# A change to a kernel

A Trainium2 kernel in raw Bass. Each change is traced through the code before it is run; then its result is given, and at the end why.

## The inputs

From the reference program:

~~~python
D_MODEL = 1024
BATCH = 1
SEQ = 512
DEPTH = 2
N_EVEN = (DEPTH + 1) // 2
N_ODD = DEPTH // 2
A_HEADS = 8
HEAD_DIM = 64
A_WIDTH = A_HEADS * HEAD_DIM
ATTN_BLOCK = 128
B_WIDTH = D_MODEL // 2
B_BLOCKS = 8
B_BLOCK_DIM = B_WIDTH // B_BLOCKS
CONV_WIDTH = 4
RG_C = 8.0
IN_AB = 3 * A_WIDTH + A_HEADS + 2 * B_WIDTH
C_WIDTH = 2 * D_MODEL
C_GROUPS = 8
C_GROUP_DIM = C_WIDTH // C_GROUPS
C_CHUNK = 128
MEM_LEN = 256
X_HEADS = 4
X_HEAD_DIM = D_MODEL // X_HEADS
N_GROUPS = 4
EXPERTS_PER_GROUP = 8
N_EXPERTS = N_GROUPS * EXPERTS_PER_GROUP
TOP_K = 2
D_EXPERT = D_MODEL // 2
EPS = 1e-6
kernel_name = "hybrid_fox_rglru_gmlp_hmoe"
~~~

The reference program's inputs, by name, type and shape:

~~~text
x: float32 [1, 512, 1024]
mem: float32 [1, 256, 1024]
norm_mix: float32 [2, 1024]
norm_cross: float32 [2, 1024]
norm_mem: float32 [2, 1024]
norm_ffn: float32 [2, 1024]
ab_w_in: float32 [1, 1024, 2568]
ab_f_bias: float32 [1, 8]
ab_q_gain: float32 [1, 64]
ab_k_gain: float32 [1, 64]
ab_conv_w: float32 [1, 4, 512]
ab_conv_b: float32 [1, 512]
ab_wa: float32 [1, 8, 64, 64]
ab_ba: float32 [1, 512]
ab_wx: float32 [1, 8, 64, 64]
ab_bx: float32 [1, 512]
ab_lambda: float32 [1, 512]
ab_w_out: float32 [1, 1024, 1024]
c_w_in: float32 [1, 1024, 4096]
c_b_in: float32 [1, 4096]
c_v_gain: float32 [1, 2048]
c_w_s: float32 [1, 8, 128, 128]
c_b_s: float32 [1, 8, 128]
c_w_out: float32 [1, 2048, 1024]
x_wq: float32 [2, 1024, 1024]
x_wkv: float32 [2, 1024, 2048]
x_wo: float32 [2, 1024, 1024]
x_q_gain: float32 [2, 256]
x_k_gain: float32 [2, 256]
moe_wg: float32 [2, 1024, 4]
moe_bg: float32 [2, 4]
moe_we: float32 [2, 1024, 32]
moe_be: float32 [2, 32]
moe_w_gate: float32 [2, 32, 1024, 512]
moe_w_up: float32 [2, 32, 1024, 512]
moe_w_down: float32 [2, 32, 512, 1024]
~~~

## The kernel

This version passes the check below. Parts that the changes do not touch are left out, as marked.

~~~python
from contextlib import ExitStack
import concourse.bass as bass
from concourse import mybir
F32 = mybir.dt.float32
F32R = mybir.dt.float32r
U32 = mybir.dt.uint32
I32 = mybir.dt.int32
ACT = mybir.ActivationFunctionType
ALU = mybir.AluOpType
AX = mybir.AxisListType
P = 128
D = 1024
KD = D // P
T = 512
TM = T // P
MEM = 256
MM = MEM // P
LAYERS = 2
EPS = 1e-6
A_HEADS, A_DIM = 8, 64
X_HEADS, X_DIM = 4, 256
A_W = A_HEADS * A_DIM
B_W = 512
CONV = 4
RG_C = 8.0
C_W = 2048
C_GROUPS, C_DIM = 8, 256
GROUPS, PER_GROUP = 4, 8
EXPERTS = GROUPS * PER_GROUP
FE = 512
KF = FE // P
SLOTS = 64
PASSES = T // SLOTS
BIG = 1e30
PAIRS = EXPERTS // 2
BATCHES = PAIRS // 2
STAGES = 6
# ... lines 38 to 43 stand in the diff
STEPS = 4
def dense_plan():
    plan, unit = {}, 0
    for layer in range(LAYERS):
        dense = ([("in", 10), ("out", 4)] if layer % 2 == 0 else [("cin", 16), ("cout", 8)])
        for name, units in dense + [("kv", 6), ("xq", 4), ("kv3", 2), ("xo", 4)]:
            plan[name, layer] = (unit, units)
            unit += units
        plan["moe", layer] = (unit, EXPERTS * 6)
# ... lines 53 to 58 stand in the diff
    if _key[0] != "moe":
        STEP0[_key] = _steps
        _steps += STEPS * _n
def first_step(name, layer, c):
    return STEP0["kv3", layer] if (name, c) == ("kv", 3) else STEP0[name, layer] + 8 * c
def round_plan():
    names = []
    for l in range(LAYERS):
        names += [("nmix", l, m) for m in range(TM)]
        if l % 2 == 0:
            names += [("in", l, c) for c in range(3)] + [("f", l, 0)] + [("in", l, c) for c in (3, 4)]
            names += [("qT", l, 0), ("qT", l, 1), ("kT", l, 0), ("kT", l, 1)]
            names += [("rg", l, 0), ("rg", l, 1)]
            names += [("out", l, 0)]
            names += [("nmem", l, m) for m in range(MM)] + [("out", l, 1)]
        else:
            names += [("cin", l, c) for c in range(4)] + [("cin", l, c) for c in range(4, 8)]
            names += [("mix", l, c) for c in range(4)] + [("cout", l, 0)]
            names += [("nmem", l, m) for m in range(MM)] + [("cout", l, c) for c in range(1, 4)]
        names += [("kv", l, c) for c in range(3)]
# ... lines 79 to 82 left out
        names += [("nffn", l, m) for m in range(TM)] + [("route", l, 0), ("logits", l, 0), ("rank", l, 0)]
# ... lines 84 to 86 left out
PLAIN = {}
for _name in ROUND:
    if _name[0] not in DENSE:
        PLAIN[_name] = len(PLAIN)
NORMS = [(kind, l) for l in range(LAYERS) for kind in ("mix", "mem", "cross", "ffn")]
PACK = {}
# ... lines 93 to 103 left out
def program(nc, A, out):
    ctx = ExitStack()
    with ctx:
        at = [-(-nc.sbuf_base // 32) * 32]
        spot = {}
        def width(shape):
            n = 4
            for s in shape[1:]:
                n *= s
            return n
        def sb(name, shape, dt=F32, over=None, skip=0):
            if over is None:
                off = at[0]
                at[0] += -(-width(shape) // 32) * 32
            else:
                off = spot[over][0] + skip
                assert skip + width(shape) <= spot[over][1], (name, over)
            spot[name] = (off, width(shape))
            return nc.alloc_sbuf_tensor_at(name, shape, dt, offset=off)
        def sem(name):
# ... lines 124 to 135 stand in the diff
        ones = sb("ones", [P, P])
        causal = sb("causal", [P, P])
        iota = sb("iota", [P, SLOTS])
        halfp = sb("halfp", [P, 32])
        onecol = sb("onecol", [P, 1])
        ss = sb("ss", [P, 32])
        rstd = sb("rstd", [P, 32])
        mean = sb("mean", [P, TM])
        rnorm = sb("rnorm", [P, TM])
        rx = sb("rx", [P, TM])
        nmax = sb("nmax", [P, 32])
        rsum = sb("rsum", [P, 32])
        rinv = sb("rinv", [P, 32])
        work = sb("work", [P, 2048])
        extra = sb("extra", [P, 16384])
        small = sb("small", [P, PACKED])
        assert at[0] <= nc.sbuf_usable_end, (at[0], nc.sbuf_usable_end)
        junk = sb("junk", [P, D], over="work")
        prob = sb("prob", [P, 2, 512], over="work")
        sq = sb("sq", [P, 2, 512], over="work", skip=4096)
# ... lines 156 to 170 left out
        E = 1024
        qT = sb("qT", [A_DIM + 1, A_HEADS, T], over="extra", skip=0)
        kT = sb("kT", [A_DIM + 1, A_HEADS, T], over="extra", skip=16 * E)
        v0 = sb("v0", [P, TM, A_W], over="extra", skip=32 * E)
        xbT = sb("xbT", [P, 4, T], over="extra", skip=40 * E)
        gbT = sb("gbT", [P, 4, T], over="extra", skip=48 * E)
        kn = sb("kn", [P, TM, A_W], over="extra", skip=56 * E)
        ptA = [sb(f"ptA{h}", [P, TM, T], over="acts", skip=(8 + 16 * h) * E) for h in range(2)]
        qn = sb("qn", [P, TM, A_W], over="nat")
        xcT = sb("xcT", [P, 4, T], over="gain")
        iT = sb("iT", [P, 4, T], over="nat")
        aT = sb("aT", [P, 4, T], over="gain")
        wblk = sb("wblk", [P, 2, 4, P])
        tanhs = sb("tanhs", [P, 2, T], over="wblk")
        negc = sb("negc", [A_HEADS, T], over="work")
        zf = sb("zf", [A_HEADS, T], over="work", skip=2048)
        ef = sb("ef", [A_HEADS, T], over="work", skip=4096)
        assert at[0] <= nc.sbuf_usable_end, (at[0], nc.sbuf_usable_end)
        v1 = sb("v1", [P, TM, C_W], over="extra", skip=0)
        uT = sb("uT", [P, 16, T], over="extra", skip=32 * E)
        gh = sb("gh", [P, 16, T], F32R, over="acts")
# ... lines 192 to 198 stand in the diff
        mem = sb("mem", [P, MM, D], over="nat")
        mem_junk = sb("mem_junk", [P, D], over="wblk")
        mh = sb("mh", [P, KD, MEM], F32R, over="extra", skip=0)
        ml = sb("ml", [P, KD, MEM], F32R, over="extra", skip=8 * E)
        xkn = sb("xkn", [P, MM, D], over="extra", skip=24 * E)
        xkT = sb("xkT", [P, KD, MEM], over="extra", skip=32 * E)
        xv = sb("xv", [P, MM, D], over="extra", skip=40 * E)
        xqT = sb("xqT", [P, KD, T], over="extra", skip=48 * E)
        xqn = sb("xqn", [P, TM, D], over="extra", skip=16 * E)
        ptX = [sb(f"ptX{h}", [P, MM, T], over="extra", skip=(16 + 4 * h) * E) for h in range(2)]
        lg = sb("lg", [P, TM, 36], over="extra", skip=0)
        gpad = sb("gpad", [P, TM, 8], over="extra", skip=1 * E)
        gm8 = sb("gm8", [P, TM, 8], over="extra", skip=1 * E + 128)
        gi8 = sb("gi8", [P, TM, 8], U32, over="extra", skip=1 * E + 256)
        gif = sb("gif", [P, TM, 1], over="extra", skip=1 * E + 384)
        ge = sb("ge", [P, TM, 4], over="extra", skip=1 * E + 448)
        gee = sb("gee", [P, TM, 4], over="extra", skip=1 * E + 512)
        gw = sb("gw", [P, TM, 1], over="extra", skip=1 * E + 576)
        oh4 = sb("oh4", [P, TM, 4], over="extra", skip=1 * E + 640)
# ... lines 218 to 229 left out
        rt2 = sb("rt2", [P, TM, EXPERTS], over="extra", skip=8 * E)
        tab = sb("tab", [P, EXPERTS, TM, 2], over="extra", skip=9 * E)
        most = sb("most", [P, 1], over="extra", skip=11 * E)
        mosti = sb("mosti", [P, 1], I32, over="extra", skip=11 * E + 64)
        te = sb("te", [P, 2, TM, 2], over="extra", skip=11 * E + 128)
        tew = sb("tew", [P, 2, TM, 2], F32R, over="extra", skip=11 * E + 192)
        xg = sb("xg", [P, 2, KD, 4 * SLOTS], over="extra", skip=12 * E)
        yh = sb("yh", [P, D], F32R, over="acts", skip=0)
        yl = sb("yl", [P, D], F32R, over="acts", skip=4 * E)
        selT = sb("selT", [P, 2, T], F32R, over="acts", skip=8 * E)
        oh = sb("oh", [P, 2, TM, 4 * SLOTS], F32R, over="acts", skip=12 * E)
        sg = sb("sg", [P, FE], over="acts", skip=20 * E)
        hh = sb("hh", [P, FE], over="acts", skip=22 * E)
        hT = sb("hT", [P, KF, 2 * SLOTS], over="acts", skip=24 * E)
        tabw = sb("tabw", [P, EXPERTS, TM, 2], F32R, over="extra", skip=28 * E)
        wcol = sb("wcol", [P, 1], over="acts", skip=26 * E)
        iotac = sb("iotac", [P, SLOTS], over="extra", skip=30 * E)
        lgT = sb("lgT", [GROUPS + EXPERTS, T], over="extra", skip=12 * E)
        xn = sb("xn", [P, TM, D], over="extra", skip=32 * E)
# ... lines 249 to 255 stand in the diff
        stage_used = sem("stage_used")
        consts_ready = sem("consts_ready")
        params = sem("params_loaded")
        x_loaded = [sem(f"x_loaded{m}") for m in range(TM)]
        gain_loaded = [sem("gain_loaded0"), sem("gain_loaded1")]
        squares = sem("squares")
        norm_rstd = sem("norm_rstd")
        var_ready, rstd_ready = sem("var_ready"), sem("rstd_ready")
        nat_ready = sem("nat_ready")
        hi_ready = sem("hi_ready")
        sq_ready, sq_used = sem("sq_ready"), sem("sq_used")
        heads_ready = sem("heads_ready")
        res_added = sem("res_added")
        out_stored = sem("out_stored")
        S = {n: sem(n) for n in (
            "small_loaded0 small_loaded1 small_loaded2 small_hi small_lo "
            "f_z f_e f_ln negc_ready c_row v_ready xb_ready sp_e sp_ln xc_ready rg_sig rg_l rg_exp rg_var "
            "rg_sqrt rec_ready rec_hi rec_lo gate_ready "
            "s_done mx_done p_done pn_done pt_done pt_copied o_done o_hi o_copied "
            "mem_loaded v_pre v_out vbias_loaded bs_loaded v_scaled ws_loaded ws_masked ws_turned wsT_ready gt_ready gt_hi gt_lo "
            "g_sub g_exp e_sub e_exp cnt_ready tab_ready "
            "xn_hi xn_lo tabw_ready oh_ready x_gathered xg_ready sel_done selT_ready slot_w wcol_ready silu_done "
            "h_ready hT_done hT_ready yh_ready y_split mixed y_added"
        ).split()}
        over_full = [sem(f"over_full{l}") for l in range(LAYERS)]
        over_step = [sem(f"over_step{l}") for l in range(LAYERS)]
        chain, achain, pchain = sem("dve_chain"), sem("act_chain"), sem("pool_chain")
        settled = sem("settled")
# ... lines 284 to 295 left out
            w, col = {"in": (A["ab_w_in"][0], IN_COL[c % 5]),
                      "out": (A["ab_w_out"][0], 512 * c),
                      "cin": (A["c_w_in"][0], 512 * ((c + 4) % 8)),
                      "kv": (A["x_wkv"][l], 512 * c),
                      "kv3": (A["x_wkv"][l], 512 * 3),
                      "xq": (A["x_wq"][l], 512 * c),
                      "xo": (A["x_wo"][l], 512 * c)}[name]
            return kcols(w, col, 512)[:, 4 * (u % 2):4 * (u % 2) + 4], 512
        def row_bcast(v, n):
            return v.rearrange("(a n) -> a n", a=1).to_broadcast([P, n])
        def expert_unit(l, q, j):
            stage, p = divmod(j, 2)
            if stage < 4:
                w = A["moe_w_gate" if stage < 2 else "moe_w_up"]
                src = w[l][bass.ds(q * 2 + p, 1)].rearrange("a (p k) f -> p (a k) f", p=P)
                return src[:, 4 * (stage % 2):4 * (stage % 2) + 4], 512
            src = A["moe_w_down"][l][bass.ds(q * 2 + p, 1)].rearrange("a (p k) f -> p (a k) f", p=P)
            return src[:, 2 * (stage - 4):2 * (stage - 4) + 2], 1024
        def units_before(unit):
# ... lines 315 to 321 stand in the diff
            if not isinstance(n, int) or n > 0:
                eng.wait_ge(s, n)
        def nats_upto(kind, l):
            done = NORMS[:NORMS.index((kind, l)) + 1]
            return sum(MM if k == "mem" else TM for k, _ in done)
        def settle(eng):
            eng.sem_inc(settled, 1)
        def round_done(eng, name):
            if name[0] in DENSE:
                eng.wait_ge(w_used, first_step(*name) + 8)
            else:
                eng.wait_ge(acc_done, PLAIN[name] + 1)
            return 4 * (ROUND[name] % 2)
        def took(name):
            return taken[ROUND[name] % 2]
        def wait_taken(eng, name):
            eng.wait_ge(taken[ROUND[name] % 2], ROUND[name] // 2 + 1)
        def all_taken(eng, next_name):
            r = ROUND[next_name] if next_name in ROUND else len(ROUND)
            eng.wait_ge(taken[0], (r + 1) // 2)
            eng.wait_ge(taken[1], r // 2)
        def split_hi(act, pos, upto):
# ... lines 344 to 350 stand in the diff
            return max(pos, upto)
        def split_lo(dve, pos, upto):
            for t in range(pos, upto):
                unit, s = unit_of_step(t)
                dve.wait_ge(wh_ready, t + 1)
                dve.tensor_tensor(wl[:, t % STAGE, :], ring[:, unit % RING, 512 * s:512 * (s + 1)],
                                  wh[:, t % STAGE, :].bitcast(F32), ALU.subtract).then_inc(wl_ready, 1)
            return max(pos, upto)
        def unit_of_step(t):
            for key, t0 in STEP0.items():
                if t0 <= t < t0 + STEPS * PLAN[key][1]:
                    return PLAN[key][0] + (t - t0) // STEPS, (t - t0) % STEPS
            raise AssertionError(t)
        N_STEPS = _steps
        items_a = [(h, i) for h in range(A_HEADS) for i in range(TM)]
        items_x = [(h, i) for h in range(X_HEADS) for i in range(TM)]
        SCORES, T_BANK, O_BANK = 3, 3, 5
        SHAPE = {"a": (1, 2, 2), "x": (2, 1, 1)}
        PT = {"a": ptA, "x": ptX}
        HEAD0 = {("a", 0): 0, ("x", 0): A_HEADS, ("x", 1): A_HEADS + X_HEADS}
        GROUP0 = {("a", 0): 0, ("x", 0): A_HEADS // 2, ("x", 1): A_HEADS // 2 + X_HEADS}
        ATT0 = {}
        n_att = 0
        for l in range(LAYERS):
            if l % 2 == 0:
                ATT0["a", l] = n_att
                n_att += len(items_a)
            ATT0["x", l] = n_att
            n_att += len(items_x)
        @block.sync
# ... lines 381 to 406 stand in the diff
                    with sp.Fori(1, PASSES) as c:
                        with sp.If(n > c * SLOTS):
                            sp.wait_ge(stage_used, STAGES * PAIRS * (l + 1))
                            with sp.Fori(0, PAIRS) as e:
                                for part, k in enumerate((0, 10, 12)):
                                    sp.wait_ge(over_step[l], c * (OVER * PAIRS) + e * OVER + (1 - OVER * PAIRS + k))
                                    for j in range(4):
                                        src, cols = expert_unit(l, e, 4 * part + j)
                                        sp.dma_start(slot(u0 + j, cols), src).then_inc(over_full[l], 16)
                            sp.wait_ge(over_step[l], c * (OVER * PAIRS) + 1)
                            settle(sp)
                        sp.nop()
                sp.nop()
            sp.wait_ge(out_stored, 16 * TM)
        @block.tensor
        def _(pe):
            pe.wait_ge(consts_ready, 1)
            def begin(name):
                r = ROUND[name]
                after(pe, taken[r % 2], r // 2)
                return 4 * (r % 2)
            def dense(name, l, c, hi, lo, cols=512, flip=False, rows=TM, ready=None):
                b = begin((name, l, c))
                per = 512 // cols
                for s in range(8):
                    t = first_step(name, l, c) + s
                    pe.wait_ge(wl_ready, t + 1)
                    for kk in range(per):
# ... lines 435 to 437 left out
                        for m in range(rows):
                            for i, (w, a) in enumerate(((wh, hi), (wl, hi), (wh, lo))):
                                flags = dict(start=(k == 0 and i == 0), stop=(k == 8 * per - 1 and i == 2))
                                if flip:
                                    mm = pe.matmul(ps[:, b + m, 0:T], w[:, t % STAGE, m * P:(m + 1) * P],
                                                   a[:, k, :], **flags)
                                else:
                                    mm = pe.matmul(ps[:, b + m, 0:cols], a[:, k, m * P:(m + 1) * P],
                                                   w[:, t % STAGE, kk * cols:(kk + 1) * cols], **flags)
                    mm.then_inc(w_used, 1)
            nats = [0]
            def norm_T(kind, l, tiles):
                for m in tiles:
# ... lines 451 to 453 left out
                    for k in range(KD):
                        mm = pe.transpose(ps[:, b + k // 4, (k % 4) * P:(k % 4 + 1) * P],
                                          xn[:, m, k * P:(k + 1) * P] if kind == "nffn"
                                          else nat[:, m % 2, k * P:(k + 1) * P], ident[:, :])
                    mm.then_inc(acc_done, 1)
# ... lines 459 to 461 left out
            def thin(name, l, which):
# ... lines 463 to 468 left out
                mm.then_inc(acc_done, 1)
            def attention(kind, l, items, nk_of, score, head_values, next_name):
# ... lines 471 to 473 left out
                def scores(n):
                    if n >= SCORES:
                        pe.wait_ge(S["p_done"], n0 + n - SCORES + 1)
                    score(*items[n], n % SCORES).then_inc(S["s_done"], 1)
                def transposes(n):
                    h, i = items[n]
# ... lines 480 to 494 left out
                for n in range(len(items)):
                    if n + SCORES - 1 < len(items):
# ... lines 497 to 500 left out
                values(len(items) // TM - 1)
                pe.wait_ge(S["o_copied"], g0 + len(items) // TM // heads)
            def fox(l):
                for c in range(3):
                    dense("in", l, c, ah, al)
                thin("f", l, 0)
                for c in (3, 4):
                    dense("in", l, c, ah, al, flip=True)
                for name, src, n in (("qT", qn, 1), ("kT", kn, 2)):
                    pe.wait_ge(heads_ready, n)
                    for r in range(2):
                        b = begin((name, l, r))
                        for j in range(4):
                            h = 4 * r + j
                            for m in range(TM):
                                mm = pe.transpose(ps[0:A_DIM, b + j, m * P:(m + 1) * P],
                                                  src[:, m, h * A_DIM:(h + 1) * A_DIM], ident[:, :])
                        mm.then_inc(acc_done, 1)
                pe.wait_ge(S["xc_ready"], 1)
                for g in range(2):
# ... lines 521 to 523 left out
                    mm.then_inc(acc_done, 1)
# ... lines 525 to 537 left out
                dense("out", l, 0, ah, al, ready=lambda k: after(pe, S["rec_lo"], k - 3))
                norm_T("nmem", l, range(MM))
                dense("out", l, 1, ah, al)
            def gmlp(l):
                for c in range(4):
                    dense("cin", l, c, ah, al)
                for c in range(4, 8):
                    dense("cin", l, c, ah, al, flip=True)
                pe.wait_ge(S["v_scaled"], TM)
                pe.wait_ge(S["wsT_ready"], 1)
                for r in range(4):
# ... lines 549 to 554 left out
                    mm.then_inc(acc_done, 1)
                for c in range(4):
                    dense("cout", l, c, gh, gl, cols=256,
# ... lines 558 to 560 left out
            def cross(l):
                split_written("nmem", l, MM)
                for c in range(3):
                    dense("kv", l, c, mh, ml, rows=MM)
# ... lines 565 to 567 left out
                for r in range(2):
# ... lines 569 to 573 left out
                    mm.then_inc(acc_done, 1)
                split_written("ncross", l, TM)
                for c in range(2):
                    dense("xq", l, c, ah, al)
                dense("kv", l, 3, mh, ml, rows=MM)
                for r in range(2):
# ... lines 580 to 585 left out
                    mm.then_inc(acc_done, 1)
# ... lines 587 to 599 left out
                for c in range(2):
                    dense("xo", l, c, ah, al)
# ... lines 602 to 630 left out
                                       start=(k == 0), stop=(k == KD - 1))
                return mm
            def hidden_T():
                for k in range(KF):
                    mm = pe.transpose(ps[:, TURN, k * P:(k + 1) * P], hh[:, k * P:(k + 1) * P], ident[:, :])
                return mm
            def down(part, w):
                for k in range(2 * part, 2 * part + 2):
                    for half in range(2):
                        for p in range(2):
                            mm = pe.matmul(ps[p * SLOTS:(p + 1) * SLOTS, Y + half, :],
                                           hT[:, k, p * SLOTS:(p + 1) * SLOTS], w(p)[:, k % 2, 512 * half:512 * (half + 1)],
                                           start=(k == 0), stop=(k == KF - 1))
                return mm
            def experts(l):
                u0 = PLAN["moe", l][0]
                q0, b0 = PAIRS * l, BATCHES * l
                all_taken(pe, ("nmix", l + 1, 0))
                def unit(q, stage, p):
                    return u0 + 2 * STAGES * q + 2 * stage + p
# ... lines 651 to 657 stand in the diff
                        pe.wait_ge(S["oh_ready"], b0 + b + 1)
                    if bank == GATHER:
                        after(pe, S["xg_ready"], 4 * (b0 + b) + block)
                    gather(b, bank, block).then_inc(S["x_gathered"], 1)
                def do_weights(q):
                    if q == 0:
                        pe.wait_ge(S["tabw_ready"], l + 1)
                    pe.wait_ge(S["oh_ready"], b0 + q // 2 + 1)
                    after(pe, S["h_ready"], q0 + q)
                    slot_weights(q // 2, q % 2, lambda m: tabw[:, 2 * q:2 * q + 2, m, :]).then_inc(S["slot_w"], 1)
                def do_slots(q):
                    pe.wait_ge(S["oh_ready"], b0 + q // 2 + 1)
                    after(pe, S["y_added"], 4 * (q0 + q - 1))
                    if q == 1 and l + 1 < LAYERS:
                        pe.wait_ge(S["wsT_ready"], 1)
                    slots_T(q // 2, q % 2).then_inc(S["sel_done"], 1)
                def do_mix(q, m, bank):
                    if m == 0:
                        pe.wait_ge(S["y_split"], q0 + q + 1)
                        pe.wait_ge(S["selT_ready"], q0 + min(q + 2, PAIRS))
# ... lines 678 to 684 left out
                def do_hidden(q, bank, part):
# ... lines 686 to 689 left out
                    elif part == 0:
# ... lines 691 to 693 left out
                    hidden_in(bank, q // 2, q % 2, part, w).then_inc(stage_used, 1)
                def do_down(q, part):
                    if part == 0:
                        pe.wait_ge(S["hT_ready"], q0 + q + 1)
                        after(pe, S["y_added"], 4 * (q0 + q))
                    down(part, loaded(q, 4 + part)).then_inc(stage_used, 1)
                def pair(q):
                    b = q // 2
                    more = b + 1 < BATCHES
                    do_hidden(q, GATE, 0)
                    if q:
                        do_mix(q - 1, 0, MIX)
                        do_mix(q - 1, 1, Y)
                    else:
                        do_gather(0, 3, Y + 1)
                        do_slots(0)
                        do_weights(0)
                    do_hidden(q, GATE, 1)
                    do_hidden(q, UP, 0)
# ... lines 713 to 718 stand in the diff
                        pe.wait_ge(S["xg_ready"], 4 * b0 + 4)
                        for g in range(C_GROUPS):
                            mm = pe.transpose(ps[:, MIX + g // 4, (g % 4) * P:(g % 4 + 1) * P], wsn[:, g, :], ident[:, :])
# ... lines 722 to 728 stand in the diff
                    if q + 1 < PAIRS:
                        do_weights(q + 1)
# ... lines 731 to 738 stand in the diff
                do_gather(0, 2, MIX + 1)
                for q in range(PAIRS - 1):
                    pair(q)
                pe.wait_ge(S["tab_ready"], l + 1)
                n = pe.value_load(mosti[0:1, 0:1], min_val=0, max_val=T)
                pair(PAIRS - 1)
                for m, bank in enumerate((MIX, Y, GATE, MIX)):
                    if m == 3:
                        pe.wait_ge(S["y_added"], 4 * (q0 + PAIRS - 1) + 1)
                    do_mix_last(m, bank)
                pe.wait_ge(S["y_added"], TM * PAIRS * (l + 1))
                with pe.If(n > SLOTS):
                    with pe.Fori(1, PASSES) as c:
                        with pe.If(n > c * SLOTS):
                            with pe.Fori(0, PAIRS) as e:
                                at_ = lambda k: c * (OVER * PAIRS) + e * OVER + (1 - OVER * PAIRS + k)
                                def fetched(part):
                                    pe.wait_ge(over_full[l], c * (192 * PAIRS) + e * 192 + (64 * (part + 1) - 192 * PAIRS))
                                pe.wait_ge(over_step[l], at_(3))
# ... lines 758 to 769 left out
                                hidden_in(GATE, 0, 0, 0, lambda p: slot(u0 + p, 512))
                                hidden_in(GATE, 0, 0, 1, lambda p: slot(u0 + 2 + p, 512)).then_inc(over_step[l], 1)
                                pe.wait_ge(over_step[l], at_(11))
                                fetched(1)
                                hidden_in(UP, 0, 0, 0, lambda p: slot(u0 + p, 512))
                                hidden_in(UP, 0, 0, 1, lambda p: slot(u0 + 2 + p, 512)).then_inc(over_step[l], 1)
# ... lines 776 to 779 left out
                                down(0, lambda p: slot(u0 + p, 1024))
                                down(1, lambda p: slot(u0 + 2 + p, 1024)).then_inc(over_step[l], 1)
# ... lines 782 to 788 left out
            for l in range(LAYERS):
# ... lines 790 to 793 left out
                norm_T("nffn", l, range(TM))
                split_written("nffn", l, TM)
                thin("route", l, l + 1)
                wait_taken(pe, ("route", l, 0))
# ... lines 798 to 800 left out
                mm.then_inc(acc_done, 1)
# ... lines 802 to 811 left out
                mm.then_inc(acc_done, 1)
                experts(l)
        @block.scalar
        def _(act):
# ... lines 816 to 827 left out
            def split_next():
                pos[0] = split_hi(act, pos[0], min(pos[0] + STAGE, N_STEPS))
            nsq = [0]
            def tile_square(src, m, throwaway):
                after(act, squares, nsq[0])
                nsq[0] += 1
                act.activation(throwaway[:, :], src[:, m, :], ACT.Square, scale=float(D) ** -0.5,
# ... lines 835 to 841 left out
            def tile_hi(name, dst, m, kts, k0=0):
                b = round_done(act, name)
                src = ps[:, b:b + -(-kts // 4), :].rearrange("p a (k n) -> p (a k) n", n=P)
                act.activation(dst[:, k0:k0 + kts, m * P:(m + 1) * P], src, ACT.Copy).then_inc(hi_ready, 1)
# ... lines 846 to 864 left out
            def copy_out(name, dst, tiles, func=ACT.Copy, bias=None):
                b = round_done(act, name)
                for m in tiles:
                    kw = {} if bias is None else dict(bias=bias(m))
# ... lines 869 to 871 left out
            def attention(kind, l, items, nk_of, hooks):
# ... lines 873 to 875 left out
                def exps(n):
                    h, i = items[n]
# ... lines 878 to 883 left out
                def copies(n):
                    h, i = items[n]
# ... lines 886 to 897 left out
                for n in range(len(items)):
                    if n + 1 < len(items):
# ... lines 900 to 905 left out
                output_hi(len(items) // TM // heads - 1)
# ... lines 907 to 1021 left out
            def experts(l):
                q0, b0 = PAIRS * l, BATCHES * l
                for m in range(TM):
                    act.activation(xnh[:, m, :], xn[:, m, :], ACT.Copy).then_inc(S["xn_hi"], 1)
                b = round_done(act, ("route", l, 0))
                act.activation(lgT[:, :], ps[0:GROUPS + EXPERTS, b, :], ACT.Copy).then_inc(took(("route", l, 0)), 1)
                act.wait_ge(S["g_sub"], l + 1)
                act.activation(gee[:, :, :], ge[:, :, :], ACT.Exp).then_inc(S["g_exp"], 1)
                act.wait_ge(S["e_sub"], l + 1)
                act.activation(ex[:, :, :], ed[:, :, :], ACT.Exp).then_inc(S["e_exp"], 1)
                def gathered(b, block, bank):
                    act.wait_ge(S["x_gathered"], 4 * (b0 + b) + block + 1)
                    act.activation(xg[:, b % 2, 2 * block:2 * block + 2, :],
                                   ps[:, bank, :].rearrange("p (k n) -> p k n", n=4 * SLOTS), ACT.Copy)\
                       .then_inc(S["xg_ready"], 1)
                def pair(q):
                    b = q // 2
                    more = b + 1 < BATCHES
                    if q == 0:
                        gathered(0, 3, Y + 1)
# ... lines 1042 to 1061 stand in the diff
                for q in range(PAIRS - 1):
                    pair(q)
                act.wait_ge(S["tab_ready"], l + 1)
                n = act.value_load(mosti[0:1, 0:1], min_val=0, max_val=T)
                pair(PAIRS - 1)
                with act.If(n > SLOTS):
                    with act.Fori(1, PASSES) as c:
                        with act.If(n > c * SLOTS):
                            with act.Fori(0, PAIRS) as e:
                                at_ = lambda k: c * (OVER * PAIRS) + e * OVER + (1 - OVER * PAIRS + k)
                                act.wait_ge(over_step[l], at_(4))
                                act.activation(xg[:, 0, :, 0:P],
                                               ps[:, MIX:MIX + 2, :].rearrange("p a (k n) -> p (a k) n", n=P), ACT.Copy)\
                                   .then_inc(over_step[l], 1)
                                act.wait_ge(over_step[l], at_(10))
                                silu().then_inc(over_step[l], 1)
                                act.wait_ge(over_step[l], at_(14))
                                hidden_copy().then_inc(over_step[l], 1)
                                act.wait_ge(over_step[l], at_(16))
                                results_hi().then_inc(over_step[l], 1)
# ... lines 1082 to 1085 left out
            for l in range(LAYERS):
# ... lines 1087 to 1097 left out
                norm("nffn", l, lambda m: x_square(2 * l + 1, m))
# ... lines 1099 to 1104 left out
        def _(dve):
# ... lines 1106 to 1117 left out
            def split_next():
                pos[0] = split_lo(dve, pos[0], min(pos[0] + STAGE, N_STEPS))
            rstds, sqs = [0], [0]
            def scale(kind, l, m, src):
# ... lines 1122 to 1130 left out
                out_ = {"nffn": xn, "nmem": mem}.get(kind)
                to, of, by = nat[:, m % 2, :] if out_ is None else out_[:, m, :], src[:, m, :], gain[:, n % 2, :]
                if kind == "nffn":
# ... lines 1134 to 1150 left out
            def tile_lo(name, hi, lo, m, kts):
# ... lines 1152 to 1154 left out
                src = ps[:, b:b + -(-kts // 4), :].rearrange("p a (k n) -> p (a k) n", n=P)
                dve.tensor_tensor(lo[:, 0:kts, m * P:(m + 1) * P], src,
# ... lines 1157 to 1177 left out
            def residual(name, cols, last):
                b = round_done(dve, name)
                c = name[2]
                for m in range(TM):
                    xs = x[:, m, c * cols:(c + 1) * cols]
                    ins = dve.tensor_tensor(xs, ps[:, b + m, 0:cols], xs, ALU.add)
                    if last:
                        ins.then_inc(res_added, 1)
                if last:
# ... lines 1187 to 1189 left out
            def attention(kind, l, items, nk_of, hooks):
                n0, g0 = ATT0[kind, l], GROUP0[kind, l]
                o_banks, o_buffers, heads = SHAPE[kind]
                def maxima(n):
                    w = nk_of(items[n][1]) * P
# ... lines 1195 to 1197 left out
                def normalise(n):
                    w = nk_of(items[n][1]) * P
# ... lines 1200 to 1211 left out
                for n in range(len(items)):
                    normalise(n)
                    if n + SCORES - 1 < len(items):
# ... lines 1215 to 1219 left out
                output_lo(len(items) // TM // heads - 1)
            def fox(l):
# ... lines 1222 to 1238 left out
                for dst, src in ((ef[:, :], zf[:, :]), (spl[:, :], lam[:, :])):
                    link(dve.tensor_scalar(dst, src, -1.0, None, ALU.mult))
                    dve.tensor_tensor(dst, dst, src, ALU.min).then_inc(S["f_z"], 1)
# ... lines 1242 to 1372 left out
            def cross(l):
                last = ("out", l, 1, 512) if l % 2 == 0 else ("cout", l, 3, 256)
                args = (MM, 2, X_DIM)
                xkh = lambda c: lambda: head_scales(("kv", l, c), *args, lambda m: xkn[:, m, 512 * c:512 * (c + 1)])
                split(("kv", l), 0, {3: lambda: residual(last[:3], last[3], True)})
# ... lines 1378 to 1401 left out
            def route(l):
# ... lines 1403 to 1476 left out
            def xn_los(l):
                all_taken(dve, ("route", l, 0))
# ... lines 1479 to 1481 left out
                ins.then_inc(S["xn_lo"], 1)
# ... lines 1483 to 1565 left out
            for l in range(LAYERS):
# ... lines 1567 to 1572 left out
                norm("nffn", l)
                xn_los(l)
                route(l)
                experts(l)
        @block.gpsimd
        def _(pool):
# ... lines 1579 to 1624 left out
            for l in range(LAYERS):
# ... lines 1626 to 1632 left out
                else:
                    round_done(pool, ("nmix", l, TM - 1))
                    pool.dma_start(vbias[:, :], row_bcast(A["c_b_in"][0, C_W:2 * C_W], C_W)).then_inc(S["vbias_loaded"], 16)
                    pool.dma_start(bs[:, :, :], A["c_b_s"][0].rearrange("(a g) t -> a g t", a=1)
                                   .to_broadcast([P, C_GROUPS, P])).then_inc(S["bs_loaded"], 16)
                    power(TM)
                    pool.wait_ge(S["v_pre"], 4 * TM)
                pool.dma_start(mem[:, :, :], mem_in).then_inc(S["mem_loaded"], 16)
                load_gain("mem", l)
                load_gain("cross", l)
                norm_power(MM)
                if l % 2:
                    for kt in range(16):
                        pool.wait_ge(S["gt_hi"], kt + 1)
                        pool.tensor_tensor(gl[:, kt, :], gt[:, kt % 2, :], gh[:, kt, :].bitcast(F32),
                                           ALU.subtract).then_inc(S["gt_lo"], 1)
                norm_power(TM)
                load_gain("ffn", l)
                power(2 * MM)
                power(2 * MM)
                power(2 * TM)
                power(2 * TM)
                pool.wait_ge(S["o_copied"], GROUP0["x", l] + X_HEADS)
                pool.dma_start(wsmall[:, :, 0:GROUPS], A["moe_wg"][l].rearrange("(p k) n -> p k n", p=P))\
                    .then_inc(S[f"small_loaded{l + 1}"], 16)
                pool.dma_start(wsmall[:, :, GROUPS:36], A["moe_we"][l].rearrange("(p k) n -> p k n", p=P))\
                    .then_inc(S[f"small_loaded{l + 1}"], 16)
# ... lines 1660 to 1665 stand in the diff
                                       pattern=[[0, C_GROUPS], [-1, P]], channel_multiplier=1).then_inc(S["ws_masked"], 1)
_BIG = ["x", "mem", "norm_mix", "norm_cross", "norm_mem", "norm_ffn", "ab_w_in", "ab_w_out", "c_w_in", "c_b_in",
        "c_w_s", "c_b_s", "c_w_out", "x_wq", "x_wkv", "x_wo", "moe_wg", "moe_we", "moe_w_gate", "moe_w_up", "moe_w_down"]
def layout(inputs):
    import numpy as np
    a = {n: np.asarray(inputs[n]) for n in inputs}
    arrays = {n: np.ascontiguousarray(a[n]) for n in _BIG}
    packed = np.zeros((P, PACKED), np.float32)
    def put(name, value):
        lo, n, parts, _ = PACK[name]
        packed[0:parts, lo:lo + n] = value
    cols = lambda v: v.reshape(-1, P).T
    put("fbias", a["ab_f_bias"][0][:, None])
    put("qg", a["ab_q_gain"][0][:, None])
    put("kg", a["ab_k_gain"][0][:, None])
    put("convw", a["ab_conv_w"][0].reshape(CONV, 4, P).transpose(2, 1, 0).reshape(P, 4 * CONV))
    for name, key in (("convb", "ab_conv_b"), ("bab", "ab_ba"), ("bxb", "ab_bx"), ("lam", "ab_lambda"),
                      ("vg", "c_v_gain")):
        put(name, cols(a[key][0]))
    put("ub", cols(a["c_b_in"][0, 0:C_W]))
    for name, key in (("xqg", "x_q_gain"), ("xkg", "x_k_gain"), ("gcol", "norm_ffn")):
        put(name, np.concatenate([cols(a[key][l]) for l in range(LAYERS)], axis=1))
# ... lines 1688 to 1696 left out
def kernel(**inputs):
# ... lines 1698 to 1701 left out
    aps = {n: nc.dram_tensor(f"in_{n}", v.shape, F32, kind="ExternalInput").ap() for n, v in arrays.items()}
    out = nc.dram_tensor("out_x", (1, T, D), F32, kind="ExternalOutput").ap()
    program(nc, aps, out)
    r = _run(nc, [{f"in_{n}": v for n, v in arrays.items()}], core_ids=[0])
    return r.results[0]["out_x"]
~~~

## The check

Each version is built for the chip and then run in the instruction-level simulator with its race detector on. The run must end, and the outputs must be finite and agree with the reference within bounds. A version can fail by a data race, a semaphore race, a deadlock, NaN or inf, wrong values, a read of memory that it has not written, or a refusal by the build. The simulator fills memory that was never written with NaN and refuses most reads of bytes that still belong to an earlier tile.

## Change 1, to the kernel above

~~~diff
--- before.py
+++ after.py
@@ -38,6 +38,7 @@
 OVER = 26
 GATE, UP, TURN, Y, GATHER, MIX, SEL = 0, 1, 2, 3, 5, 6, 6
 RING = 6
+MOE_RING = 8
 UNIT = 2048
 STAGE = 3
 THIN = (KD - 1) * (GROUPS + EXPERTS) + P
@@ -53,6 +54,21 @@
         unit += EXPERTS * 6
     return plan
 PLAN = dense_plan()
+def ring_plan():
+    where, nth, last, prev, loads = {}, {}, {}, {}, [0] * MOE_RING
+    for (name, _), (u0, n) in PLAN.items():
+        if name == "moe":
+            last.pop(RING, None)
+            last.pop(RING + 1, None)
+        for unit in range(u0, u0 + n):
+            s = unit % RING
+            if name == "moe":
+                s = (unit - u0) % MOE_RING
+                s = (u0 + s) % RING if s < RING else s
+            loads[s] += 1
+            where[unit], nth[unit], prev[unit], last[s] = s, loads[s], last.get(s), unit
+    return where, nth, prev
+SLOT, NTH_LOAD, USED_BY = ring_plan()
 STEP0 = {}
 _steps = 0
 for _key, (_u, _n) in PLAN.items():
@@ -124,12 +140,15 @@
             return ctx.enter_context(nc.semaphore(name))
         x = sb("x", [P, TM, D])
         ring = sb("ring", [P, RING, UNIT])
-        wh = sb("wh", [P, STAGE, 512], F32R)
-        wl = sb("wl", [P, STAGE, 512], F32R)
+        split_buf = sb("split_buf", [P, 2 * STAGE * 512])
+        wh = sb("wh", [P, STAGE, 512], F32R, over="split_buf")
+        wl = sb("wl", [P, STAGE, 512], F32R, over="split_buf", skip=STAGE * 2048)
+        slot6 = sb("slot6", [P, UNIT], over="split_buf")
         acts = sb("acts", [P, 8192])
         ah = sb("ah", [P, KD, T], F32R, over="acts")
         al = sb("al", [P, KD, T], F32R, over="acts", skip=16384)
         nat = sb("nat", [P, 2, D])
+        slot7 = sb("slot7", [P, UNIT], over="nat")
         gain = sb("gain", [P, 2, D])
         ident = sb("ident", [P, P])
         before = sb("before", [P, P])
@@ -192,7 +211,7 @@
         gl = sb("gl", [P, 16, T], F32R, over="extra", skip=32 * E)
         vbias = sb("vbias", [P, 2048], over="nat")
         wsT = sb("wsT", [P, C_GROUPS, P], over="wblk")
-        wsn = sb("wsn", [P, C_GROUPS, P], over="nat", skip=4 * E)
+        wsn = sb("wsn", [P, C_GROUPS, P], over="acts", skip=28 * E)
         bs = sb("bs", [P, C_GROUPS, P], over="work", skip=4096)
         gt = sb("gt", [P, 2, T], over="work")
         vjunk = sb("vjunk", [P, T], over="extra", skip=36 * E)
@@ -249,7 +268,7 @@
         xnl = sb("xnl", [P, TM, D], F32R, over="extra", skip=32 * E)
         xnh = sb("xnh", [P, TM, D], F32R, over="extra", skip=48 * E)
         ps = ctx.enter_context(nc.psum_tensor("ps", [P, 8, 512], F32))
-        ring_full = [sem(f"ring_full{i}") for i in range(RING)]
+        ring_full = [sem(f"ring_full{i}") for i in range(MOE_RING)]
         wh_ready, wl_ready, w_used = sem("wh_ready"), sem("wl_ready"), sem("w_used")
         acc_done = sem("acc_done")
         taken = [sem("taken0"), sem("taken1")]
@@ -315,7 +334,9 @@
             dense = sum(min(max(unit - u, 0), n) for (name, _), (u, n) in PLAN.items() if name != "moe")
             return dense, unit - dense
         def slot(unit, cols):
-            return ring[:, unit % RING, :].rearrange("p (k n) -> p k n", n=cols)
+            s = SLOT[unit]
+            mine = ring[:, s, :] if s < RING else (slot6, slot7)[s - RING][:, :]
+            return mine.rearrange("p (k n) -> p k n", n=cols)
         def thin_view(w):
             return w[:, 0:KD * 36].rearrange("p (k n) -> p k n", n=36)
         def after(eng, s, n):
@@ -344,7 +365,7 @@
             for t in range(pos, upto):
                 unit, s = unit_of_step(t)
                 if s == 0:
-                    act.wait_ge(ring_full[unit % RING], 16 * (unit // RING + 1))
+                    act.wait_ge(ring_full[SLOT[unit]], 16 * NTH_LOAD[unit])
                 after(act, w_used, t - STAGE + 1)
                 act.activation(wh[:, t % STAGE, :], ring[:, unit % RING, 512 * s:512 * (s + 1)],
                                ACT.Copy).then_inc(wh_ready, 1)
@@ -381,26 +402,31 @@
         def _(sp):
             for m in range(TM):
                 sp.dma_start(x[:, m, :], x_in[:, m, :]).then_inc(x_loaded[m], 16)
-            def free_slot(unit):
-                if unit >= RING:
-                    dense, moe = units_before(unit - RING + 1)
-                    if dense > units_before(unit - RING)[0]:
+            def free_slot(unit, l):
+                user = USED_BY[unit]
+                if user is not None:
+                    dense, moe = units_before(user + 1)
+                    if dense > units_before(user)[0]:
                         sp.wait_ge(wl_ready, STEPS * dense)
                     else:
                         sp.wait_ge(stage_used, (moe + 1) // 2)
+                elif SLOT[unit] == RING:
+                    sp.wait_ge(w_used, STEPS * units_before(unit)[0])
+                elif SLOT[unit] == RING + 1:
+                    sp.wait_ge(acc_done, PLAIN["nffn", l, TM - 1] + 1)
             for (name, l), (u0, n) in PLAN.items():
                 if name != "moe":
                     for u in range(u0, u0 + n):
-                        free_slot(u)
+                        free_slot(u, l)
                         src, cols = dense_unit(name, l, u - u0)
-                        sp.dma_start(slot(u, cols), src).then_inc(ring_full[u % RING], 16)
+                        sp.dma_start(slot(u, cols), src).then_inc(ring_full[SLOT[u]], 16)
                     continue
                 for q in range(PAIRS):
                     for j in range(2 * STAGES):
                         u = u0 + 2 * STAGES * q + j
-                        free_slot(u)
+                        free_slot(u, l)
                         src, cols = expert_unit(l, q, j)
-                        sp.dma_start(slot(u, cols), src).then_inc(ring_full[u % RING], 16)
+                        sp.dma_start(slot(u, cols), src).then_inc(ring_full[SLOT[u]], 16)
                 sp.wait_ge(S["tab_ready"], l + 1)
                 n = sp.value_load(mosti[0:1, 0:1], min_val=0, max_val=T)
                 with sp.If(n > SLOTS):
@@ -651,7 +677,7 @@
                 def loaded(q, stage):
                     for p in range(2):
                         u = unit(q, stage, p)
-                        pe.wait_ge(ring_full[u % RING], 16 * (u // RING + 1))
+                        pe.wait_ge(ring_full[SLOT[u]], 16 * NTH_LOAD[u])
                     return lambda p: slot(unit(q, stage, p), 512 if stage < 4 else 1024)
                 def do_gather(b, block, bank):
                     if block == 0:
@@ -713,6 +739,8 @@
                     if q:
                         do_mix(q - 1, 2, MIX)
                         do_mix(q - 1, 3, Y)
+                    if more:
+                        do_gather(b + 1, 2 * (q % 2), GATHER)
                     if q == 0 and l + 1 < LAYERS:
                         pe.wait_ge(S["selT_ready"], q0 + 1)
                         pe.wait_ge(S["ws_masked"], 1)
@@ -722,7 +750,7 @@
                         mm.then_inc(S["ws_turned"], 1)
                     do_hidden(q, UP, 1)
                     if more:
-                        do_gather(b + 1, 2 * (q % 2), GATHER)
+                        do_gather(b + 1, 2 * (q % 2) + 1, GATHER)
                     pe.wait_ge(S["h_ready"], q0 + q + 1)
                     after(pe, S["hT_ready"], q0 + q)
                     hidden_T().then_inc(S["hT_done"], 1)
@@ -731,8 +759,6 @@
                         do_slots(q + 1)
                     do_down(q, 0)
                     do_down(q, 1)
-                    if more:
-                        do_gather(b + 1, 2 * (q % 2) + 1, GATHER)
                 pe.wait_ge(S["xn_lo"], l + 1)
                 do_gather(0, 0, GATHER)
                 do_gather(0, 1, Y)
@@ -1042,20 +1068,20 @@
                     act.wait_ge(stage_used, STAGES * (q0 + q) + 2)
                     after(act, S["h_ready"], q0 + q)
                     silu().then_inc(S["silu_done"], 1)
+                    if more:
+                        gathered(b + 1, 2 * (q % 2), GATHER)
                     if q == 0 and l + 1 < LAYERS:
                         act.wait_ge(S["ws_turned"], 1)
                         act.activation(wsT[:, :, :], ps[:, MIX:MIX + 2, :].rearrange("p a (g n) -> p (a g) n", n=P),
                                        ACT.Copy).then_inc(S["wsT_ready"], 1)
-                    if more:
-                        gathered(b + 1, 2 * (q % 2), GATHER)
                     act.wait_ge(S["hT_done"], q0 + q + 1)
                     after(act, stage_used, STAGES * (q0 + q))
                     hidden_copy().then_inc(S["hT_ready"], 1)
+                    if more:
+                        gathered(b + 1, 2 * (q % 2) + 1, GATHER)
                     act.wait_ge(stage_used, STAGES * (q0 + q + 1))
                     after(act, S["mixed"], 4 * (q0 + q))
                     results_hi().then_inc(S["yh_ready"], 1)
-                    if more:
-                        gathered(b + 1, 2 * (q % 2) + 1, GATHER)
                 gathered(0, 0, GATHER)
                 gathered(0, 1, Y)
                 gathered(0, 2, MIX + 1)
@@ -1660,6 +1686,7 @@
                 norm_power(TM)
                 if l + 1 < LAYERS:
                     load_gain("mix", l + 1)
+                    wait_taken(pool, ("route", l, 0))
                     pool.dma_start(wsn[:, :, :], A["c_w_s"][0].rearrange("g t s -> t g s")).then_inc(S["ws_loaded"], 16)
                     pool.wait_ge(S["ws_loaded"], 16)
                     pool.affine_select(out=wsn[:, :, :], in_=wsn[:, :, :], compare_op=ALU.is_ge, fill=0.0, base=0,
~~~

### Trace

1. Hunks in order.
   - `MOE_RING = 8` and `ring_plan` give every unit a slot, a load count and a previous user.
   - `split_buf` carries `wh` and `wl`. `slot6` aliases `split_buf` and `slot7` aliases `nat`.
   - `wsn` moves from `nat` to `acts` at 28E.
   - `ring_full` grows to 8 semaphores.
   - `slot` selects through `SLOT`, and the ACT split waits on `NTH_LOAD`.
   - `free_slot` gains waits on `w_used` and `acc_done`, and PE `loaded` uses the new counts.
   - PE moves both gathers of a pair earlier in bank 5, and ACT moves the matching `gathered` calls.
   - Pool waits for `taken` of route before loading `wsn`.

2. The plan with numbers. Layer 0 dense has 10+4+6+4+2+4 = 30 units, so moe 0 is 30..221. Layer 1 dense has 40, units 222..261, and moe 1 starts at 262. With 30 % 6 = 0, moe 0 index i takes slot i % 8. With 262 % 6 = 4, the first six of moe 1 take slots 4,5,0,1,2,3, then 6 and 7. Dense units stay at `unit % RING`, which agrees with the ACT and DVE reads of `ring[:, unit % RING, ...]`.

3. Do the ring waits free the right user?
   - Unit 30, slot 0: the previous user is 24, so the wait is `wl_ready` 100, the end of unit 24's subtract.
   - Unit 38 (i=8): the user is 30, moe = 1, so `stage_used` 1, which is stage 0's matmuls.
   - Unit 222: the user is i=184, moe = 185, so `stage_used` 93, covering stage index 92.
   - Unit 270 (moe 1, i=8): the user is 262, moe = 193, so 97.
   - The last unit of moe 1, i=191 in slot 7, has user i=183: moe = 376, so 188, exactly index 187.

   Each reload follows a consumer that had waited for the earlier full count, so no two loads of one slot share a semaphore in flight. The Trainium skill's DMA page names that hazard, and it is avoided here.

4. `slot6` bytes. `split_buf` is 2·3·512·4 = 12288 bytes, the same as the two old buffers. `slot6` takes 8192, which is all of `wh` and the first 2048 of `wl`. Could its first load hit live split data? `last.pop(RING, None)` makes the user None, and SP runs `sp.wait_ge(w_used, STEPS * units_before(unit)[0])`: 120 for unit 36 and 280 for unit 268. `mm.then_inc(w_used, 1)` comes once per step, so every dense matmul of the layer has finished. The ACT write and the DVE read of `wh` precede it through `wh_ready` and `wl_ready`.

5. The way back: can ACT write `wh` for layer 1 while PE reads i=190? A split of unit 222 needs its `ring_full`, which SP issues only after all of moe 0, so ACT cannot sit in that split ahead of its experts work. The last ACT pair waits `stage_used, STAGES * (q0 + q + 1)` = 96, so PE's last read of `slot6` is finished. DVE's `wl` writes follow `wh_ready`.

6. `slot7` over `nat`, 8192 bytes, whole. The wait is `acc_done` past ("nffn", l, 3). For nffn, PE transposes `xn[:, m, ...]` and DVE's destination is `xn`, so `nat` was last needed by ncross and earlier aliases (`mem`, `qn`, `iT`, `vbias`), all upstream of those transposes. After moe 0 the next writer is the nmix scale. It needs x after the final `y_added`, hence after `mixed` on PE, which is issued after pair 15's downs. Pool's `vbias` load waits for the last nmix round. Lines 156 to 170 are left out; no printed alias of `nat` is live during moe.

7. Can SP block itself? At unit 36 it waits for dense matmuls whose loads it has already issued. At unit 37 it waits for nffn transposes, which need none of the later loads. Overflow uses `slot(u0 + j)` for j 0..3: slots 0..3 in layer 0 and 4,5,0,1 in layer 1, all in the ring.

8. `wsn` at `acts` 28E is 8·128·4 = 4096 bytes, ending at 32768, the exact end of `acts`. In moe, `hT` ends at 26E and `wcol` sits at 26E, so nothing printed overlaps. `al` does cover 28E..32E. Is its last reader done? Route thin reads `ah` and `al`, and `wait_taken(pool, ("route", l, 0))` passes only after ACT's `lgT` copy, which waited for route's `acc_done`. That closes the overwrite. The later overwrite of `al` by layer 1 nmix comes after PE's transposes by the y chain. Route needs no Pool work printed after this wait, so no cycle appears.

9. PE gather order, pair 0. Gather(1,0) stands after UP part 0 and waits `xg_ready` 4, met by the four prologue copies. Next come the ws transposes in banks 6 and 7, then UP part 1, then gather(1,1), which waits `xg_ready` 5. ACT after silu(0), which needs only the two GATE stages, runs `gathered(1, 0)`, giving 5, then the ws copy, hidden copy, `gathered(1,1)`, results. PE's `hidden_T` needs h, from silu and UP1, both reachable. Down needs `hT_ready`, which ACT gives before waiting on `stage_used` 6.

10. Middle pair q=5: gathers (3,2) and (3,3) wait 14 and 15. ACT supplied 14 in pair 4 after the hidden copy, and 15 comes directly after silu(5). The last pairs 14 and 15 have `more` false and skip both on both engines. Order within `x_gathered` and `xg_ready` stays monotone.

11. Does ACT overwrite `xg[:, (b+1) % 2]` while batch b-1 is still read? silu(q) with q = 2b waits `stage_used` 6(q0+q)+2, so pair 2b-1 is fully past. Bank 5 is guarded by `xg_ready` before each gather. `do_weights` and `do_slots` formerly ran with gather data pending in bank 5, as they do now.

12. The remaining question is `oh_ready`. Gather(b+1,0) now waits `oh_ready` b0+b+2 before UP part 1, where before it waited after it. If DVE built that one-hot only after h(2b), which needs UP1, PE and DVE would wait on each other. DVE's experts lines (1483 to 1565) are left out, so the order there is not shown. The buffer `oh[:, (b+1) % 2]` is free once pair 2b-1's slots and weights are made, during pair 2b-2, so an earlier build is possible. The printed lines show no cycle.

13. Weighing. Slot counts, aliases, bank 5 and the `wsn` move all close on printed waits, and no operand changes its legality. The riskiest new access is the `slot6` DMA over `wh` and `wl`, closed by the `w_used` wait. The one open place is where DVE builds the next one-hot; a deadlock there ranks first among failures. The forecast is a pass.

Verdict before the run: it passes the check (chance of passing: 77 in 100).

### Result

The version passed the check.

## Why change 1 passed

A near version failed with a data race:

~~~text
RaceCondition: Single-core race (core 0)
WRITE(wsn_110) without proper synchronization with prior op READ(al_57) which is PE instruction #1781, but this WRITE is only synchronized with PE instructions through #1760. The current op is SDMA packets on SWDGE queue 0 (qPoolDynamic) engines 0,1,2,3,4,5,6,7,8,9,10,11,12,13,14,15 (#11 on engine 0).
Prior Instruction I-3396 :  PE Matmult out=[dt.float32@ps_set:[[4096, 128], [1, 512]]] in=[dt.float32r@al_57_set+3072:[[4096, 128], [1, 512]], dt.float32r@whs_85_set+216:[[380, 128], [1, 128]]] start_tensor_calc=False stop_tensor_calc=False tile_size=(128, 128) tile_position=(0, 0) 
[cut]
~~~

From that version to this one:

~~~diff
--- before.py
+++ after.py
@@ -1687,5 +1687,5 @@
                 if l + 1 < LAYERS:
                     load_gain("mix", l + 1)
-                    pool.wait_ge(S["xn_lo"], l + 1)
+                    wait_taken(pool, ("route", l, 0))
                     pool.dma_start(wsn[:, :, :], A["c_w_s"][0].rearrange("g t s -> t g s")).then_inc(S["ws_loaded"], 16)
                     pool.wait_ge(S["ws_loaded"], 16)
~~~

The easiest place to break is the new home of `wsn`: `over="acts", skip=28 * E`, bytes 28672 to 32768. `al` starts at byte 16384 of `acts` and gives each k 2048 bytes, so `wsn` lies exactly on `al[:, 6:8]`. The route product still reads those columns.

The line that keeps it right is `wait_taken(pool, ("route", l, 0))`. ACT raises that semaphore on the `lgT` copy, which follows `round_done(act, ("route", l, 0))`. That in turn waits for the `acc_done` increment on route's last matmul. The Trainium skill states that matmuls complete in program order, so every route read of `al` is over before the Pool queue issues the load.

The near version waited for `S["xn_lo"]`, which DVE raises after `all_taken(dve, ("route", l, 0))`. That call covers only the rounds before route. The message shows the consequence: WRITE(wsn_110) is ordered with PE only through #1760, while #1781 still reads `al_57_set+3072`. Element 3072 is 6·512, the k = 6 column where `wsn` begins, and the `whs` operand marks it as the thin product: its row of 380 elements is `THIN`, 7·36 + 128, and its offset 216 is 6·36.

The deciding rule comes from the code, and the message confirms it: a reuse must be ordered behind the old tile's last reader. The first loads into the other new aliases, `slot6` and `slot7`, close on the `w_used` and `acc_done` waits in `free_slot`; the way back to `wh`, `wl` and `nat` rests on the waits of steps 5 and 6.

On a chip. No chip run of this version is shown, and a pass in the simulator leaves that open.

The trace in hindsight. The forecast was right. Step 8 decided it: it found that `al` covers 28E to 32E and closed the overlap through `wait_taken` and ACT's `lgT` copy. The near run failed on exactly that pair.

Step 9 is false in "met by the four prologue copies": three `gathered` calls stand in ACT's prologue, and the fourth, `gathered(0, 3, Y + 1)`, opens pair 0. It still precedes the wait's need, so the count of 4 is met.

Steps 6 and 12 rested on left-out lines: other aliases of `nat`, and where DVE builds the next one-hot. The pass settles the feared deadlock of step 12 for the run made. Whether the overflow branch ran is not shown.

To carry over. When a buffer is moved onto another tile's bytes, find the last instruction that reads the old tile and check that the new writer's wait follows that instruction, not merely an earlier round or a neighbouring stage.
